# A change to a kernel

A Trainium2 kernel in raw Bass for eight cores. Each change is traced through the code before it is run; then its result is given, and at the end why.

## The inputs

From the reference program:

~~~python
D_MODEL = 1024
BATCH = 16
SEQ = 2048
DEPTH = 1
D_FF = 2816
N_HEADS = 8
QK_NOPE_DIM = 64
QK_ROPE_DIM = 32
QK_HEAD_DIM = QK_NOPE_DIM + QK_ROPE_DIM
V_HEAD_DIM = 64
Q_LORA_RANK = 384
KV_LORA_RANK = 256
CONV_DIM = 1024
CONV_WIDTH = 3
ROPE_THETA = 10000.0
Q_BLOCK = 128
NORM_EPS = 1e-6
ATTN_OUT_DIM = N_HEADS * V_HEAD_DIM
N_BRANCHES = 2
IN_SIZES = (Q_LORA_RANK, KV_LORA_RANK, QK_ROPE_DIM, CONV_DIM, CONV_DIM, CONV_DIM, D_MODEL, D_MODEL)
IN_DIM = sum(IN_SIZES)
IN_SPLITS = tuple(int(s) for s in np.cumsum(IN_SIZES)[:-1])
kernel_name = "hybrid_mla_shortconv_macaron_block"
def setup_inputs(seed: int = 0) -> dict:
    key = jax.random.key(seed)
    ks = jax.random.split(key, 32)
    def w(k, shape, fan_in):
        return jax.random.normal(k, shape, jnp.float32) * fan_in ** -0.5
    def gain(k, n):
        return 1.0 + 0.02 * jax.random.normal(k, (n,), jnp.float32)
    positions = jnp.broadcast_to(jnp.arange(SEQ, dtype=jnp.int32)[None, :], (BATCH, SEQ))
    return {
        "x": jax.random.normal(ks[0], (BATCH, SEQ, D_MODEL), jnp.float32),
        "positions": positions,
        "ffn1_norm": gain(ks[1], D_MODEL),
        "ffn1_w_gate": w(ks[2], (D_MODEL, D_FF), D_MODEL),
        "ffn1_w_up": w(ks[3], (D_MODEL, D_FF), D_MODEL),
        "ffn1_w_down": w(ks[4], (D_FF, D_MODEL), D_FF),
        "mix_norm": gain(ks[5], D_MODEL),
        "w_in": w(ks[6], (D_MODEL, IN_DIM), D_MODEL),
        "gate_bias": 0.01 * jax.random.normal(ks[7], (N_BRANCHES * D_MODEL,), jnp.float32),
        "q_a_norm": gain(ks[8], Q_LORA_RANK),
        "w_uq": w(ks[9], (Q_LORA_RANK, N_HEADS * QK_HEAD_DIM), Q_LORA_RANK),
        "kv_a_norm": gain(ks[10], KV_LORA_RANK),
        "w_uk": w(ks[11], (KV_LORA_RANK, N_HEADS * QK_NOPE_DIM), KV_LORA_RANK),
        "w_uv": w(ks[12], (KV_LORA_RANK, N_HEADS * V_HEAD_DIM), KV_LORA_RANK),
        "q_head_norm": gain(ks[13], QK_HEAD_DIM),
        "k_head_norm": gain(ks[14], QK_HEAD_DIM),
        "w_proj_attn": w(ks[15], (ATTN_OUT_DIM, D_MODEL), ATTN_OUT_DIM),
        "conv_w": w(ks[16], (CONV_WIDTH, CONV_DIM), CONV_WIDTH),
        "w_proj_conv": w(ks[17], (CONV_DIM, D_MODEL), CONV_DIM),
        "w_out": w(ks[18], (D_MODEL, D_MODEL), D_MODEL),
        "ffn2_norm": gain(ks[19], D_MODEL),
        "ffn2_w_gate": w(ks[20], (D_MODEL, D_FF), D_MODEL),
        "ffn2_w_up": w(ks[21], (D_MODEL, D_FF), D_MODEL),
        "ffn2_w_down": w(ks[22], (D_FF, D_MODEL), D_FF),
    }
~~~

## The kernel

This version passes the check below. Parts that the changes do not touch are left out, as marked.

~~~python
import math
import numpy as np
import concourse.bass as bass
import concourse.mybir as mybir
from concourse.bass_utils import run_bass_kernel_spmd
F32 = mybir.dt.float32
BF16 = mybir.dt.bfloat16
I32 = mybir.dt.int32
AF = mybir.ActivationFunctionType
ALU = mybir.AluOpType
AX = mybir.AxisListType
NCORES = 8
S = 2048
D = 1024
DFF = 2816
NH = 8
DQK = 96
QL = 384
KVL = 256
TOK = 4096
G = 512
TPG = G // 128
NG = TOK // G
GPS = S // G
NTILE = TOK // 128
NFC = DFF // 128
EPS = 1e-6
NSLOT = 4
SLOTF = 5632
SM_SHIFT = math.sqrt(96.0)
KR = [(0, 4), (4, 11), (11, 22)]
NDELAY = 2
P_G1, P_GM, P_G2 = 0, 8, 16
P_GQ, P_GKV = 24, 27
P_GQH, P_GKH = 29, 125
P_GB = 221
P_CW = 237
P_INVF = 261
P_ID = 277
P_TRI = 405
P_GQC = 533
P_GKC = 534
NPAR = 535
class Dep:
    __slots__ = ("name", "w", "r", "excl")
    def __init__(self, name="", excl=False):
        self.name = name
        self.w = {}
        self.r = {}
        self.excl = excl
class Eng:
    def __init__(self, name):
        self.name = name
        self.sem = None
        self.count = 0
        self.ops = []
        self.known = {}
class FW:
    def __init__(self, nc):
        self.nc = nc
        self.sems = {}
        self.E = {k: Eng(k) for k in ("pe", "act", "dve", "pool", "sp")}
        for k, e in self.E.items():
            if k != "sp":
                e.sem = self.new_sem("e_" + k)
        self.dma_vals = {}
        self.nwaits = 0
        self.nops = 0
    def new_sem(self, name):
        self.sems[name] = self.nc.alloc_semaphore(name)
        return name
    def new_dma_sem(self, name):
        k = self.new_sem("d_" + name)
        self.dma_vals[k] = 0
        return k
    def _collect(self, eng, reads, writes):
        deps = {}
        def add(semk, val):
            if deps.get(semk, 0) < val:
                deps[semk] = val
# ... lines 81 to 99 left out
    def _emit_waits(self, eng, deps):
        for semk, val in deps.items():
            if eng.known.get(semk, 0) >= val:
                continue
            for e2 in self.E.values():
                if e2.sem == semk:
                    assert val <= e2.count, f"wait on unsignaled event {semk} {val}>{e2.count}"
            eng.known[semk] = val
            h = self.sems[semk]
            eng.ops.append(lambda e, h=h, val=val: e.wait_ge(h, val))
            self.nwaits += 1
    @staticmethod
    def _flat(lst):
        out = []
        for d in lst:
            if isinstance(d, (list, tuple)):
                out.extend(FW._flat(d))
            else:
                out.append(d)
        return out
    def op(self, engname, fn, reads=(), writes=(), signal=True):
        eng = self.E[engname]
        reads = self._flat(reads)
        writes = self._flat(writes)
        self._emit_waits(eng, self._collect(eng, reads, writes))
        self.nops += 1
        if signal:
            eng.count += 1
            val = eng.count
            h = self.sems[eng.sem]
            eng.ops.append(lambda e, fn=fn, h=h: fn(e).then_inc(h, 1))
        else:
            val = eng.count + 1
            eng.ops.append(lambda e, fn=fn: fn(e))
        ev = (val, eng.name)
        for d in writes:
            d.w = {eng.sem: ev}
            d.r = {}
        for d in reads:
            if any(d is w_ for w_ in writes):
                continue
            d.r[eng.sem] = ev
        return ev
    def dma(self, issuer, semk, fns, reads=(), writes=()):
        eng = self.E[issuer]
        reads = self._flat(reads)
        writes = self._flat(writes)
        self._emit_waits(eng, self._collect(eng, reads, writes))
        h = self.sems[semk]
        for fn in fns:
            self.dma_vals[semk] += 16
            eng.ops.append(lambda e, fn=fn, h=h: fn(e).then_inc(h, 16))
        ev = (self.dma_vals[semk], "dma:" + semk)
        for d in writes:
            d.w = {semk: ev}
            d.r = {}
        for d in reads:
            if any(d is w_ for w_ in writes):
                continue
            d.r[semk] = ev
        return ev
    def wait(self, engname, reads):
        eng = self.E[engname]
        self._emit_waits(eng, self._collect(eng, self._flat(reads), ()))
    def final_wait(self, engname, semks):
        eng = self.E[engname]
        for semk in semks:
            h = self.sems[semk]
            v = self.dma_vals[semk]
            if v > 0:
                eng.ops.append(lambda e, h=h, v=v: e.wait_ge(h, v))
    def replay(self):
        with self.nc.Block() as block:
            @block.tensor
            def _(e):
                for f in self.E["pe"].ops:
                    f(e)
            @block.scalar
            def _(e):
                for f in self.E["act"].ops:
                    f(e)
            @block.vector
            def _(e):
                for f in self.E["dve"].ops:
                    f(e)
            @block.gpsimd
            def _(e):
                for f in self.E["pool"].ops:
                    f(e)
            @block.sync
            def _(e):
                for f in self.E["sp"].ops:
                    f(e)
FFN_GU = 2 * 8 * 128
FFN_D = NFC * 128
RING = 14336
UQKV = 3 * 768 + 2 * 1024
NWS = 16
def piece_sizes():
# ... lines 199 to 212 left out
    return sz
def stage_order(ng):
    st = [("f1", 0)]
    if ng > 1:
        st.append(("f1", 1))
    for g in range(ng):
        st.append(("mx", g))
        if g >= 1 and g + 1 < ng:
            st.append(("f1", g + 1))
        st.append(("f2", g))
    return st
def pack_weights(inp):
    f32 = np.float32
    def kt(w):
        K, N = w.shape
        return w.reshape(K // 128, 128, N).transpose(1, 0, 2)
# ... lines 229 to 260 left out
    for n, F in sz.items():
# ... lines 262 to 265 left out
    par = np.zeros((128, NPAR), f32)
    def col(v, n):
        return np.asarray(v, f32).reshape(n, 128).T
# ... lines 269 to 288 left out
def build_program(ng=NG, order=None):
    recording = order is None
    order = [] if recording else order
    nc = bass.Bass("TRN2", target_bir_lowering=False)
    sizes = piece_sizes()
    offs = {}
    o = 0
    for n, F in sizes.items():
        offs[n] = o
        o += F
    WTOT = o
    x_d = nc.dram_tensor("x", [NG, 128, 8, G], F32, kind="ExternalInput").ap()
    pos_d = nc.dram_tensor("pos", [128, NTILE], I32, kind="ExternalInput").ap()
    par_d = nc.dram_tensor("par", [128, NPAR], F32, kind="ExternalInput").ap()
    ws_d = nc.dram_tensor("ws", [128, WTOT], F32, kind="ExternalInput").ap()
    out_d = nc.dram_tensor("out", [NG, 128, 8, G], F32, kind="ExternalOutput").ap()
    fw = FW(nc)
    sb = nc.alloc_sbuf_tensor
    op = fw.op
    par = sb("par_sb", [128, NPAR], F32)
    d_parg = Dep("parg")
    d_par = [Dep("par"), d_parg]
    pos_t = sb("pos_sb", [128, NTILE], I32)
    d_pos = Dep("pos")
    identb = sb("identb", [128, 128], BF16)
    d_id = Dep("id")
    trib = sb("trib", [128, 128], BF16)
    d_tri = Dep("tri")
    sinT = sb("sinT", [128, NTILE, 16], F32)
    cosT = sb("cosT", [128, NTILE, 16], F32)
    d_sin, d_cos = Dep("sin"), Dep("cos")
# ... lines 320 to 326 left out
    d_x = [[Dep(f"x{i}_{c}") for c in range(8)] for i in range(2)]
    hTb = [sb(f"hT{i}", [128, 8, G], BF16) for i in range(2)]
    d_hTb = [[Dep(f"hT{i}_{c}") for c in range(8)] for i in range(2)]
    actT = sb("actT", [128, NFC, G], BF16)
    d_act = [Dep(f"act{c}") for c in range(NFC)]
    KT = sb("KT", [128, NH, S], BF16)
    d_KT = [Dep(f"KT{t}") for t in range(S // 128)]
    Vc = sb("Vc", [128, S // 128, NH, 65], BF16)
    d_V = [Dep(f"V{t}") for t in range(S // 128)]
    QT = sb("QT", [128, NH, G], BF16)
    d_QT = [Dep(f"QT{t}") for t in range(TPG)]
    attn_tok = sb("attn_tok", [128, TPG, 512], BF16)
    d_atok = [Dep(f"atok{t}") for t in range(TPG)]
    attnT = sb("attnT", [128, 4, G], BF16)
    d_attnT = [Dep(f"attnT{t}") for t in range(TPG)]
    convT = sb("convT", [128, 8, G], BF16)
    d_conv = [Dep(f"conv{c}") for c in range(8)]
    mrgT = QT
    d_mrg = [Dep(f"mrg{c}") for c in range(8)]
    carry = sb("carry", [128, 8, 2], F32)
    d_carry = [Dep(f"carry{c}") for c in range(8)]
    ring = sb("ring", [128, RING], BF16)
    s_w = [fw.new_dma_sem(f"w{i}") for i in range(NWS)]
    uqkv = sb("uqkv", [128, UQKV], BF16)
    d_uqkv = Dep("uqkv")
    wqv = uqkv[:, 0:2304].rearrange("p (k n) -> p k n", k=3)
    wkv = uqkv[:, 2304:4352].rearrange("p (k n) -> p k n", k=2)
    sqb = [sb(f"sq{i}", [128, G], F32) for i in range(2)]
    d_sq = [Dep(f"sq{i}") for i in range(2)]
    onesB = sb("onesB", [128, 128], BF16)
    d_onesB = Dep("onesB")
    accs = [sb(f"acc{i}", [128, G], F32) for i in range(2)]
    d_accs = [Dep(f"acc{i}") for i in range(2)]
    sqv = [t[:].bitcast(BF16) for t in sqb]
    acc3 = [sqv[0][:, 0:512], sqv[0][:, 512:1024], sqv[1][:, 0:512]]
    d_acc3 = [d_sq[0], d_sq[0], d_sq[1]]
    rbc = sb("rbc", [128, G], F32)
    d_rbc = Dep("rbc")
    rbcv = rbc[:].bitcast(BF16)
# ... lines 366 to 387 left out
    def act_view(c0, nch, dtype, n):
        ap = actT[:, c0:c0 + nch, :].rearrange("p a b -> p (a b)")
        if dtype == F32:
            ap = ap.bitcast(F32)
        return ap[:, 0:n], [d_act[c] for c in range(c0, c0 + nch)]
    conv_f = convT[:].rearrange("p a b -> p (a b)")
    SQ = conv_f[:, 0:3072].bitcast(F32).rearrange("p (h d) -> p h d", h=16)
# ... lines 395 to 407 left out
    for i in range(4):
        a_, d_ = act_view(18 + i, 1, BF16, 512)
        pt.append(a_)
        d_pt.append(d_)
    rec = sb("rec", [128, 4], F32)
# ... lines 413 to 415 left out
    d_xcs = [units[0][1], units[1][1]]
    zb = [units[2][0], units[3][0]]
    d_zb = [units[2][1], units[3][1]]
    ubv = [act_view(8 + 3 * i, 3, F32, 514) for i in range(2)]
    ub = [u[0] for u in ubv]
    d_ub = [u[1] for u in ubv]
    sa = [units[0][0], units[1][0]]
    d_sa = [units[0][1], units[1][1]]
# ... lines 424 to 438 left out
    pools = {}
    banks = [nc.alloc_psum_tensor(f"bank{i}", [128, 512], F32) for i in range(8)]
    d_bank = [Dep(f"bank{i}", excl=True) for i in range(8)]
    ALLB = tuple(range(8))
    def psum(pool=ALLB):
        i = pools.get(pool, 0)
        pools[pool] = i + 1
        i = pool[i % len(pool)]
        return banks[i], d_bank[i]
    def bview(bank):
        return bank[:].bitcast(BF16).rearrange("p (a b) -> p a b", a=8)
    s_set = fw.new_dma_sem("set")
    s_uq = fw.new_dma_sem("uq")
    s_xin = [[fw.new_dma_sem(f"xin{i}_{c}") for c in range(8)] for i in range(2)]
    s_xout = [[fw.new_dma_sem(f"xout{i}_{c}") for c in range(8)] for i in range(2)]
    ws = {"next": 0, "use": 0, "head": 0, "live": [], "old": [], "held": []}
    wdep = {}
    def w_fill(limit=None):
        while ws["next"] < (len(order) if limit is None else limit):
            i = ws["next"]
            F = sizes[order[i]]
            off = ws["head"]
            if off + F > RING:
                off = 0
            for (a, b, j) in ws["live"]:
                if a < off + F and off < b:
                    return
            if i >= NWS and any(j <= i - NWS for (_, _, j) in ws["live"]):
                return
            kill = [e for e in ws["old"] if e[0] < off + F and off < e[1]]
            ws["old"] = [e for e in ws["old"] if not (e[0] < off + F and off < e[1])]
            extra = [wdep[j] for (_, _, j) in kill]
            if i >= NWS:
                extra.append(wdep[i - NWS])
            d = Dep(f"wp{i}")
            wdep[i] = d
            wo_ = offs[order[i]]
            fw.dma("pool", s_w[i % NWS],
                   [lambda e, off=off, wo_=wo_, F=F: e.dma_start(out=ring[:, off:off + F], in_=ws_d[:, wo_:wo_ + F])],
                   writes=[d] + extra)
            ws["live"].append((off, off + F, i))
            ws["next"] += 1
            ws["head"] = off + F
    def w_release(i):
        for e in ws["live"]:
            if e[2] == i:
                ws["live"].remove(e)
                ws["old"].append(e)
                return
    def w_get(name, keep=()):
        if recording:
            order.append(name)
            return ring[:, 0:sizes[name]], Dep("none")
        i = ws["use"]
        ws["use"] += 1
        assert order[i] == name, (order[i], name)
        for (hn, hi) in list(ws["held"]):
            if hn not in keep:
                w_release(hi)
                ws["held"].remove((hn, hi))
        w_fill()
        assert i in wdep, ("weight piece not issued", name)
        ws["held"].append((name, i))
        off = [e[0] for e in ws["live"] if e[2] == i][0]
        return ring[:, off:off + sizes[name]], wdep[i]
    def rsqrt_small(dst, d_dst, src, d_src, n, mul):
        ra = n_ra[:, 0:n]
        op("act", lambda e: e.activation(out=ra, in_=src, func=AF.Ln, scale=mul, bias=epsT[:]),
           reads=[d_src, d_epsT], writes=[d_nra])
        op("act", lambda e: e.activation(out=dst, in_=ra, func=AF.Exp, scale=-0.5), reads=[d_nra], writes=[d_dst])
    def norm_sq(xb, c, ai=0):
        dst, d_dst = (accs[ai], d_accs[ai]) if c == 0 else (sqb[c % 2], d_sq[c % 2])
        op("act", lambda e: e.activation(out=dst[:], in_=xres[xb][:, c, :], func=AF.Square),
           reads=[d_x[xb][c]], writes=[d_dst])
    def norm_add(c, ai=0):
        acc, d_acc = accs[ai], d_accs[ai]
        b = c % 2
        op("dve", lambda e: e.tensor_tensor(out=acc[:], in0=acc[:], in1=sqb[b][:], op=ALU.add),
           reads=[d_acc, d_sq[b]], writes=[d_acc])
    def norm_stat(xb, c, ai=0):
        norm_sq(xb, c, ai)
        if c > 0:
            norm_add(c, ai)
    def gain_only(xb, hb, gcol, c, eng, d_g):
        g_ = par[:, gcol + c:gcol + c + 1]
        if eng == "act":
            op("act", lambda e: e.activation(out=hTb[hb][:, c, :], in_=xres[xb][:, c, :], func=AF.Copy, scale=g_),
               reads=[d_x[xb][c], d_g], writes=[d_hTb[hb][c]])
        else:
            op("dve", lambda e: e.tensor_scalar(out=hTb[hb][:, c, :], in0=xres[xb][:, c, :], scalar1=g_, scalar2=None, op0=ALU.mult),
               reads=[d_x[xb][c], d_g], writes=[d_hTb[hb][c]])
    def ln_table():
        op("act", lambda e: e.activation(out=n_ra[:, 0:1], in_=epsT[:], func=AF.Ln), reads=[d_epsT], writes=[d_nra])
    def rms_of(pb, dpb):
        op("act", lambda e: e.activation(out=rbc[:], in_=pb[:], func=AF.Ln, bias=epsT[:]),
           reads=[dpb, d_epsT], writes=[d_rbc])
        op("act", lambda e: e.activation(out=rbc[:], in_=rbc[:], func=AF.Exp, scale=-0.5),
           reads=[d_rbc], writes=[d_rbc])
    def norm_direct(pb, dpb):
        op("pe", lambda e: e.matmul(pb[:], lhsT=onesD[:], rhs=accs[0][:], start=True, stop=False),
           reads=[d_ones, d_accs[0]], writes=[dpb], signal=False)
        op("pe", lambda e: e.matmul(pb[:], lhsT=onesD[:], rhs=sqb[1][:], start=False, stop=True),
           reads=[d_ones, d_sq[1]], writes=[dpb])
        rms_of(pb, dpb)
    def norm_finish(pool):
        pb, dpb = psum(pool)
        for i in range(3):
            op("pe", lambda e, i=i: e.matmul(pb[:], lhsT=onesB[:], rhs=acc3[i], start=(i == 0), stop=(i == 2)),
               reads=[d_onesB, d_acc3[i]], writes=[dpb], signal=(i == 2))
        rms_of(pb, dpb)
    def norm_split(ai=0, parts=None):
        acc, d_acc = accs[ai], d_accs[ai]
        p3, d3 = (acc3, d_acc3) if parts is None else parts
        op("dve", lambda e: e.tensor_copy(out=p3[0], in_=acc[:]), reads=[d_acc], writes=[d3[0]])
        op("dve", lambda e: e.tensor_tensor(out=acc[:], in0=acc[:], in1=p3[0], op=ALU.subtract),
           reads=[d_acc, d3[0]], writes=[d_acc])
        op("dve", lambda e: e.tensor_copy(out=p3[1], in_=acc[:]), reads=[d_acc], writes=[d3[1]])
        op("dve", lambda e: e.tensor_tensor(out=p3[2], in0=acc[:], in1=p3[1], op=ALU.subtract),
           reads=[d_acc, d3[1]], writes=[d3[2]])
    if ng > 1:
        hTb.append(KT[:, :, S - G:S])
        d_hTb.append([[Dep(f"hT2_{c}"), d_KT[12:16]] for c in range(8)])
    hN = KT[:, :, S // 2:S // 2 + G]
    d_hN = [Dep(f"hN{c}") for c in range(8)]
    d_KTn = d_KT[8:12]
    def norm_apply(xb, hb, gcol, c):
        dst, d_dst = (hN, [d_hN[c]] + (d_KTn if c == 0 else [])) if hb is None else (hTb[hb], [d_hTb[hb][c]])
        op("dve", lambda e: e.scalar_tensor_tensor(out=dst[:, c, :], in0=xres[xb][:, c, :],
                                                    scalar=par[:, gcol + c:gcol + c + 1], in1=rbc[:],
                                                    op0=ALU.mult, op1=ALU.mult),
           reads=[d_x[xb][c], d_rbc, d_par], writes=d_dst)
    FB, AB = (0, 1, 2, 3), (4, 5, 6, 7)
    def ffn(xb, hb, f, sched, stats_after=False, tail_store=None, cold=None):
        hT, d_hT = hTb[hb], d_hTb[hb]
        def gu_mm(parts, ks, h_, d_h, last=()):
            for k in ks:
                for (a_, wv, dw, pb, dpb) in parts:
                    op("pe", lambda e, k=k, a_=a_, wv=wv, pb=pb: e.matmul(pb[:], lhsT=wv[:, a_, k, :], rhs=h_[:, k, :],
                                                                          start=(k == 0), stop=(k == 7)),
                       reads=[dw, d_h[k], last if k == 7 else ()], writes=[dpb], signal=(k == 7))
        def gu_ev(c, bg, dbg, bu, dbu):
            b = c % 2
            op("act", lambda e: e.activation(out=sg[b][:], in_=bg[:], func=AF.Silu), reads=[dbg], writes=[d_sg[b]])
            op("dve", lambda e: e.tensor_tensor(out=actT[:, c, :], in0=sg[b][:], in1=bu[:], op=ALU.mult),
               reads=[d_sg[b], dbu], writes=[d_act[c]])
            for t in sched.get(c, ()):
                t()
        def scaled_ev(c, part, bg, dbg, bu, dbu):
            b = c % 2
            if part != 1:
                op("dve", lambda e: e.tensor_tensor(out=sg[b][:], in0=bg[:], in1=rbc[:], op=ALU.mult),
                   reads=[dbg, d_rbc], writes=[d_sg[b]])
                op("act", lambda e: e.activation(out=sg[b][:], in_=sg[b][:], func=AF.Silu), reads=[d_sg[b]], writes=[d_sg[b]])
                op("dve", lambda e: e.tensor_tensor(out=sqb[b][:], in0=bu[:], in1=rbc[:], op=ALU.mult),
                   reads=[dbu, d_rbc], writes=[d_sq[b]])
            if part != 0:
                op("dve", lambda e: e.tensor_tensor(out=actT[:, c, :], in0=sg[b][:], in1=sqb[b][:], op=ALU.mult),
                   reads=[d_sg[b], d_sq[b]], writes=[d_act[c]])
        def parts_of(c, bks=None, keep=()):
            wt, dw = w_get(f"{f}gu{c}", keep=keep)
            wv = wt.rearrange("p (a k m) -> p a k m", a=2, k=8)
            return [(a_, wv, dw) + (psum(FB) if bks is None else (banks[bks[a_]], d_bank[bks[a_]])) for a_ in range(2)]
# ... lines 601 to 655 left out
    def latents(hb, g):
        gi = g % GPS
        tile0 = g * TPG
        hT, d_hT = hTb[hb], d_hTb[hb]
        ST = {}
# ... lines 661 to 679 left out
        def lat_stat():
            ps, dps = psum((6,))
            ST["ss"] = (ps, dps)
            for n in range(8):
                p3, d3 = (acc3, d_acc3) if n < 4 else (acc3k, d_acc3k)
                tt = n % 4
                for i in range(3):
                    op("pe", lambda e, n=n, i=i, p3=p3, tt=tt: e.matmul(ps[:, n:n + 1], lhsT=p3[i][:, tt * 128:(tt + 1) * 128],
                                                                        rhs=onecB[:], start=(n == 0 and i == 0), stop=(n == 7 and i == 2),
                                                                        skip_group_check=True),
                       reads=[d3[i], d_onecB], writes=[dps], signal=(n == 7 and i == 2))
        def kr_pe():
            wt, dw = w_get("kr")
            wv = wt.rearrange("p (k m) -> p k m", k=8)
            pl, dpl = psum((7,))
            for tt in range(TPG):
                for k in range(8):
                    op("pe", lambda e, k=k, tt=tt: e.matmul(pl[:, tt * 32:(tt + 1) * 32], lhsT=hT[:, k, tt * 128:(tt + 1) * 128],
                                                            rhs=wv[:, k, :], start=(k == 0), stop=(k == 7)),
                       reads=[dw, d_hT[k]], writes=[dpl], signal=(tt == TPG - 1 and k == 7))
            op("dve", lambda e: e.tensor_copy(out=krf[:], in_=pl[:, 0:128].rearrange("p (t d) -> p t d", t=TPG)),
               reads=[dpl], writes=[d_krf])
        def lat_fin():
            ps, dps = ST["ss"]
            rsqrt_small(rl[:, 0:8], d_rl, ps[:, 0:8], dps, 8, 1.0 / KVL)
            b4 = [128, TPG, 32]
            kb_ = rt[0].rearrange("p (t d) -> p t d", t=TPG)
            op("dve", lambda e: e.tensor_tensor(out=kb_, in0=krf[:], in1=par[:, None, P_GKH + 64:P_GKH + 96].broadcast_to(b4),
                                                 op=ALU.mult), reads=[d_krf, d_par], writes=d_rt[0])
            cs, sn = cosT[:, tile0:tile0 + TPG, :], sinT[:, tile0:tile0 + TPG, :]
            tm = [rt[1][:, i * 64:(i + 1) * 64].rearrange("p (t d) -> p t d", t=TPG) for i in range(2)]
            tm += [rt[2][:, i * 64:(i + 1) * 64].rearrange("p (t d) -> p t d", t=TPG) for i in range(2)]
            rope(kbr[:, :, 0:16], kbr[:, :, 16:32], kb_[:, :, 0:16], kb_[:, :, 16:32], cs, sn, tm,
                 [d_rt[1], d_rt[1], d_rt[2], d_rt[2]], [d_rt[0], d_cos, d_sin], [d_kbr])
# ... lines 714 to 745 left out
        def t_stat(tt):
            op("dve", lambda e: e.tensor_reduce(out=ssh[:, 0:16], in_=SQ[:], axis=AX.X, op=ALU.add), reads=[d_SQ], writes=[d_ssh])
            rsqrt_small(rh[:, 0:16], d_rh, ssh[:, 0:16], d_ssh, 16, 1.0 / DQK)
        def t_q(tt):
# ... lines 750 to 760 left out
            op("dve", lambda e: e.tensor_tensor(out=qr_t[:], in0=qr_t[:],
                                                 in1=par[:, None, P_GQH + 64:P_GQH + 96].broadcast_to([128, NH, 32]), op=ALU.mult),
               reads=[d_qr, d_par], writes=[d_qr])
            cosb = cosT[:, gt_, None, :].broadcast_to([128, NH, 16])
            sinb = sinT[:, gt_, None, :].broadcast_to([128, NH, 16])
# ... lines 766 to 780 left out
        def t_tr(tt):
            st = gi * TPG + tt
            tsl = slice(tt * 128, (tt + 1) * 128)
            tq, d_tq = psum(AB)
# ... lines 785 to 792 left out
            op("dve", lambda e: e.tensor_scalar(out=QT[0:96, :, tsl], in0=tqv[0:96, :, :],
                                                 scalar1=par[0:96, P_GQC:P_GQC + 1], scalar2=None, op0=ALU.mult),
               reads=[d_tq, d_par], writes=[d_QT[tt]])
            op("act", lambda e: e.activation(out=KT[0:96, :, st * 128:(st + 1) * 128], in_=tkv[0:96, :, :], func=AF.Copy,
                                              scale=par[0:96, P_GKC:P_GKC + 1]),
               reads=[d_tk, d_par], writes=[d_KT[st]])
        return lat_pe, lat_stat, kr_pe, lat_fin, t_mm, t_stat, t_q, t_k, t_tr
    def latent_sched(xb, hb, g, norm):
        lat_pe, lat_stat, kr_pe, lat_fin, t_mm, t_stat, t_q, t_k, t_tr = latents(hb, g)
        L = lambda f, *a: (lambda: f(*a))
        sc = {4: [L(lat_pe, 0), L(lat_pe, 1)],
# ... lines 804 to 807 left out
        if norm:
            sc[0] = [L(norm_split, 1)]
            sc[1] = [L(norm_finish, (4, 5))]
            sc[2] = [L(norm_apply, xb, hb, P_GM, c) for c in range(5)]
            sc[3] = [L(norm_apply, xb, hb, P_GM, c) for c in range(5, 8)]
        for tt in range(TPG):
            s0 = 9 + 5 * tt
            for i, f in ((0, t_mm), (1, t_stat), (2, t_q), (3, t_k)):
                sc.setdefault(s0 + i, []).append(L(f, tt))
            sc.setdefault(s0 + 5, []).append(L(t_tr, tt))
        return sc
    def rope(dst1, dst2, t1, t2, cosb, sinb, tmp, d_tmp, reads, writes, eng="dve"):
        a, b_, c_, d_ = tmp
        da, db, dc, dd = d_tmp
        op(eng, lambda e: e.tensor_tensor(out=a, in0=t1, in1=cosb, op=ALU.mult), reads=reads, writes=[da])
        op(eng, lambda e: e.tensor_tensor(out=b_, in0=t2, in1=sinb, op=ALU.mult), reads=reads, writes=[db])
        op(eng, lambda e: e.tensor_tensor(out=c_, in0=t1, in1=sinb, op=ALU.mult), reads=reads, writes=[dc])
        op(eng, lambda e: e.tensor_tensor(out=d_, in0=t2, in1=cosb, op=ALU.mult), reads=reads, writes=[dd])
        op(eng, lambda e: e.tensor_tensor(out=dst1, in0=a, in1=b_, op=ALU.subtract), reads=[da, db], writes=writes)
        op(eng, lambda e: e.tensor_tensor(out=dst2, in0=c_, in1=d_, op=ALU.add), reads=[dc, dd], writes=writes)
    SB_, OB_, CB_ = (0, 1, 2), (3, 4), (5, 6, 7)
    def mixer(xb, hb, g, side_m4):
        gi = g % GPS
        hT, d_hT = hTb[hb], d_hTb[hb]
        dq = []
        def conv_stream():
            for u in range(24):
                c, i_ = u // 3, u % 3
                b = c % 2
                if i_ == 0:
                    wt, dw = w_get(f"conv{c}")
                    wv = wt.rearrange("p (k i m) -> p k i m", k=8, i=3)
                    cb = []
                if i_ == 1:
                    while dq:
                        dq.pop(0)()
                cb.append(psum(CB_))
                pb_, dpb_ = cb[i_]
                wi = (0, 2, 1)[i_]
                for k in range(8):
                    op("pe", lambda e, k=k, wv=wv, pb_=pb_, wi=wi: e.matmul(pb_[:], lhsT=wv[:, k, wi, :], rhs=hT[:, k, :],
                                                                           start=(k == 0), stop=(k == 7)),
                       reads=[dw, d_hT[k]], writes=[dpb_], signal=(k == 7))
                    if k == 7 and i_ == 0:
                        if gi <= 1:
                            op("act", lambda e, b=b, pb_=pb_: e.activation(out=xcs[b][:], in_=pb_[:], func=AF.Copy),
                               reads=[dpb_], writes=[d_xcs[b]])
                        else:
                            op("dve", lambda e, b=b, pb_=pb_: e.tensor_copy(out=xcs[b][:], in_=pb_[:]), reads=[dpb_], writes=[d_xcs[b]])
                    elif k == 7 and i_ == 1:
                        conv_gate(c, b, cb)
                    elif k == 7 and i_ == 2:
                        dq.append(lambda c=c, b=b, pb_=pb_, dpb_=dpb_: op("dve", lambda e: e.tensor_tensor(
                            out=convT[:, c, :], in0=pb_[:], in1=zb[b][:], op=ALU.mult), reads=[dpb_, d_zb[b]], writes=[d_conv[c]]))
                    yield
        def conv_gate(c, b, cb):
            pg, dpg = cb[1]
            cw0 = P_CW + c * 3
            if gi == 0:
                op("dve", lambda e: e.memset(ub[b][:, 0:2], 0.0), writes=[d_ub[b]])
            else:
                op("dve", lambda e: e.tensor_copy(out=ub[b][:, 0:2], in_=carry[:, c, :]), reads=[d_carry[c]], writes=[d_ub[b]])
            op("dve", lambda e: e.tensor_tensor(out=ub[b][:, 2:514], in0=pg[:], in1=xcs[b][:], op=ALU.mult),
               reads=[dpg, d_xcs[b]], writes=[d_ub[b]])
            dq.append(lambda: op("dve", lambda e: e.tensor_copy(out=carry[:, c, :], in_=ub[b][:, 512:514]),
                                 reads=[d_ub[b]], writes=[d_carry[c]]))
            dq.append(lambda: op("dve", lambda e: e.tensor_scalar(out=zb[b][:], in0=ub[b][:, 0:512],
                                                                   scalar1=par[:, cw0:cw0 + 1], scalar2=None, op0=ALU.mult),
                                 reads=[d_ub[b], d_par], writes=[d_zb[b]]))
            for k_ in (1, 2):
                dq.append(lambda k_=k_: op("dve", lambda e: e.scalar_tensor_tensor(
                    out=zb[b][:], in0=ub[b][:, k_:k_ + 512], scalar=par[:, cw0 + k_:cw0 + k_ + 1], in1=zb[b][:],
                    op0=ALU.mult, op1=ALU.add), reads=[d_ub[b], d_par, d_zb[b]], writes=[d_zb[b]]))
        qb = gi
        nkt = 4 * qb + 4
        sc = 1.0 / math.sqrt(DQK)
        steps = [(h, kt) for h in range(NH) for kt in range(nkt)]
        st_state = {}
        def emit_S(si):
            h, kt = steps[si]
            jmin = max(0, kt - 4 * qb)
            c0 = jmin * 128
            n = 512 - c0
            ps, dps = psum(SB_)
            op("pe", lambda e: e.matmul(ps[:, 0:n], lhsT=KT[0:96, h, kt * 128:(kt + 1) * 128], rhs=QT[0:96, h, c0:512],
                                        start=True, stop=True),
               reads=[d_KT[kt]] + d_QT[jmin:], writes=[dps])
            pb = si % 4
            op("act", lambda e: e.activation(out=pt[pb][:, 0:n], in_=ps[:, 0:n], func=AF.Exp, scale=sc, bias=negM[:]),
               reads=[dps, d_negM], writes=[d_pt[pb]])
            if kt >= 4 * qb:
# ... lines 899 to 901 left out
        LOOK = 3
        nxt = 0
        i_ = pools.get(AB, 0)
        free = [AB[(i_ + n) % 4] for n in range(2)]
        pools[CB_] = [n for n in range(3) if CB_[n] in free][0]
        conv = conv_stream()
        cm = 0
        ns = len(steps)
        for si, (h, kt) in enumerate(steps):
            if si == 0:
                while cm < 5:
# ... lines 913 to 916 left out
                nxt = 3
            while cm < 192 and (cm < 12 or cm * (ns - 3) < si * 192):
                next(conv)
                cm += 1
            while nxt < ns and nxt <= si + LOOK:
                emit_S(nxt)
                nxt += 1
            for _ in range(1 if ns >= 64 else 2):
                if dq:
                    dq.pop(0)()
            pb, jmin = st_state.pop(si)
            ob = OB_[h % 2]
            Ob, dOb = banks[ob], d_bank[ob]
            Ov = Ob[:, 0:260].rearrange("p (j d) -> p j d", j=4)
            for j in range(jmin, 4):
                last = (kt == 4 * qb + j)
                op("pe", lambda e, j=j, jmin=jmin, pb=pb, kt=kt, h=h, Ov=Ov, last=last: e.matmul(
                    Ov[:, j, :], lhsT=pt[pb][:, (j - jmin) * 128:(j - jmin + 1) * 128], rhs=Vc[:, kt, h, :],
                    start=(kt == 0 and j == 0), stop=last, skip_group_check=True),
                   reads=[d_pt[pb], d_V[kt]], writes=[dOb], signal=(j == 3))
            if kt == nkt - 1:
# ... lines 938 to 941 left out
        for _ in conv:
            pass
        while dq:
            dq.pop(0)()
        def attn_tr():
            for j in range(TPG):
                tb_, d_tb = psum(ALLB)
                tv = bview(tb_)
                for fc in range(4):
                    op("pe", lambda e, j=j, fc=fc, tv=tv: e.transpose(out=tv[:, fc, :], in_=attn_tok[:, j, fc * 128:(fc + 1) * 128],
                                                                     identity=identb[:]),
                       reads=[d_atok[j], d_id], writes=[d_tb], signal=(fc == 3))
                op("act", lambda e, j=j, tv=tv: e.activation(out=attnT[:, :, j * 128:(j + 1) * 128], in_=tv[:, 0:4, :], func=AF.Copy),
                   reads=[d_tb], writes=[d_attnT[j]])
        pools[ALLB] = 0
        for c in range(8):
# ... lines 958 to 963 left out
            for k in range(8):
                op("pe", lambda e, k=k, wv=wv, pga=pga: e.matmul(pga[:], lhsT=wv[:, 12 + k, :], rhs=hT[:, k, :],
                                                                 start=(k == 0), stop=(k == 7)),
                   reads=[dw, d_hT[k]], writes=[dpga], signal=(k == 7))
            op("act", lambda e, b=b, c=c, pga=pga: e.activation(out=sa[b][:], in_=pga[:], func=AF.Sigmoid,
                                                                 bias=par[:, P_GB + c:P_GB + c + 1]),
               reads=[dpga, d_par], writes=[d_sa[b]])
            for k in range(8):
                op("pe", lambda e, k=k, wv=wv, pgb=pgb: e.matmul(pgb[:], lhsT=wv[:, 20 + k, :], rhs=hT[:, k, :],
                                                                 start=(k == 0), stop=(k == 7)),
                   reads=[dw, d_hT[k]], writes=[dpgb], signal=(k == 7))
            if c == 0:
                attn_tr()
            op("act", lambda e, b=b, c=c, pgb=pgb: e.activation(out=sbb[b][:], in_=pgb[:], func=AF.Sigmoid,
                                                                 bias=par[:, P_GB + 8 + c:P_GB + 9 + c]),
               reads=[dpgb, d_par], writes=[d_sbb[b]])
            for k in range(8):
                op("pe", lambda e, k=k, wv=wv, pyb=pyb: e.matmul(pyb[:], lhsT=wv[:, k, :], rhs=convT[:, k, :],
# ... lines 982 to 992 left out
            op("dve", lambda e, b=b, c=c: e.tensor_tensor(out=mrgT[:, c, :], in0=m1[b][:], in1=m2[b][:], op=ALU.add),
               reads=[d_m1[b], d_m2[b]], writes=[d_mrg[c]] + (d_QT if c == 0 else []))
            for t in side_m4.get(c, ()):
                t()
        def wo_mm(c, ks, wv, dw, po, dpo):
            for k in ks:
                op("pe", lambda e, k=k: e.matmul(po[:], lhsT=wv[:, k, :], rhs=mrgT[:, k, :], start=(k == 0), stop=(k == 7)),
                   reads=[dw, d_mrg[k]] + (d_QT if c == 7 and k == 7 else []), writes=[dpo], signal=(k == 7))
        def wo_ev(c, po, dpo):
            op("dve", lambda e: e.tensor_tensor(out=xres[xb][:, c, :], in0=po[:], in1=xres[xb][:, c, :], op=ALU.add),
               reads=[dpo, d_x[xb][c]], writes=[d_x[xb][c]])
            for t in side_m4.get(8 + c, ()):
                t()
        WB = (4, 5, 6, 7, 0, 1, 6, 0)
# ... lines 1007 to 1014 left out
            wo_ev(c, po, dpo)
        for c in range(3, 8):
            wt, dw = w_get(f"wo{c}")
            wv = wt.rearrange("p (k m) -> p k m", k=8)
            po, dpo = banks[WB[c]], d_bank[WB[c]]
            wo_mm(c, range(8), wv, dw, po, dpo)
            wo_ev(c, po, dpo)
        pools[FB] = 1
    def load_x(g, c):
        xb = g % 2
        fw.dma("sp", s_xin[xb][c], [lambda e: e.dma_start(out=xres[xb][:, c, :], in_=x_d[g, :, c, :])], writes=[d_x[xb][c]])
    def store_x(g, c):
        xb = g % 2
        fw.dma("sp", s_xout[xb][c], [lambda e: e.dma_start(out=out_d[g, :, c, :], in_=xres[xb][:, c, :])], reads=[d_x[xb][c]])
    s_parg = fw.new_dma_sem("parg")
    s_tr = fw.new_dma_sem("tr")
    load_x(0, 0)
    fw.dma("sp", s_parg, [lambda e: e.dma_start(out=par[:, 0:P_GQH], in_=par_d[:, 0:P_GQH])], writes=[d_parg])
    for c in range(1, 8):
        load_x(0, c)
    fw.dma("sp", s_set, [lambda e: e.dma_start(out=par[:, P_GQH:NPAR], in_=par_d[:, P_GQH:NPAR]),
                         lambda e: e.dma_start(out=pos_t[:], in_=pos_d[:, :])], writes=[d_par[0], d_pos])
    op("dve", lambda e: e.memset(hTb[1][:, 0, :], 0.0), writes=[d_hTb[1][0]])
    op("dve", lambda e: e.memset(epsT[:], EPS), writes=[d_epsT])
    op("dve", lambda e: e.memset(onesD[:], 1.0 / D), writes=[d_ones])
    op("dve", lambda e: e.memset(onesB[:], 1.0 / D), writes=[d_onesB])
    op("dve", lambda e: e.memset(onecB[:], 1.0), writes=[d_onecB])
    op("dve", lambda e: e.memset(Vc[:, :, :, 64:65], 1.0), writes=d_V)
    for i in range(20):
        op("pe", lambda e: e.matmul(banks[7][:], lhsT=hTb[1][:, 0, 0:128], rhs=hTb[1][:, 0, :], start=True, stop=True),
           reads=[d_hTb[1][0]], writes=[d_bank[7]])
    if not recording:
        w_fill(1)
        fw.wait("pool", [d_x[0][2]])
        w_fill(2)
        fw.wait("pool", [d_x[0][6]])
        w_fill()
    ln_table()
    for c in range(8):
        gain_only(0, 0, P_G1, c, "dve" if c % 2 else "act", d_parg)
        norm_sq(0, c)
        if 1 < c:
            norm_add(c - 1)
    op("dve", lambda e: e.tensor_copy(out=identb[:], in_=par[:, P_ID:P_ID + 128]), reads=[d_par], writes=[d_id])
    op("dve", lambda e: e.tensor_copy(out=trib[:], in_=par[:, P_TRI:P_TRI + 128]), reads=[d_par], writes=[d_tri])
    op("dve", lambda e: e.memset(negM[:], -SM_SHIFT), writes=[d_negM])
    op("dve", lambda e: e.tensor_copy(out=posf[:], in_=pos_t[:]), reads=[d_pos], writes=[d_posf])
    TWO_PI = 2.0 * math.pi
    C1 = 6.28125
    C2 = TWO_PI - C1
    def angles():
        op("dve", lambda e: e.tensor_tensor(out=tA[:], in0=posf[:, :, None].broadcast_to([128, NTILE, 16]),
                                             in1=par[:, None, P_INVF:P_INVF + 16].broadcast_to([128, NTILE, 16]), op=ALU.mult),
           reads=[d_posf, d_par], writes=d_tA)
    def reduce_angle(shift):
        op("dve", lambda e: e.tensor_scalar(out=tB[:], in0=tA[:], scalar1=shift, scalar2=None, op0=ALU.add),
           reads=d_tA, writes=d_tB)
        op("dve", lambda e: e.tensor_scalar(out=tI[:], in0=tB[:], scalar1=1.0 / TWO_PI, scalar2=None, op0=ALU.mult),
           reads=d_tB, writes=d_tI)
        op("dve", lambda e: e.tensor_copy(out=tC[:], in_=tI[:]), reads=d_tI, writes=d_tC)
        op("dve", lambda e: e.scalar_tensor_tensor(out=tB[:], in0=tC[:], scalar=-C1, in1=tB[:], op0=ALU.mult, op1=ALU.add),
           reads=[d_tC, d_tB], writes=d_tB)
        op("dve", lambda e: e.scalar_tensor_tensor(out=tB[:], in0=tC[:], scalar=-C2, in1=tB[:], op0=ALU.mult, op1=ALU.add),
           reads=[d_tC, d_tB], writes=d_tB)
        op("dve", lambda e: e.tensor_scalar(out=tB[:], in0=tB[:], scalar1=-3.1415925, scalar2=3.1415925, op0=ALU.max, op1=ALU.min),
           reads=d_tB, writes=d_tB)
    def sine(dst, d_dst):
        op("act", lambda e: e.activation(out=dst[:], in_=tB[:], func=AF.Sin), reads=d_tB, writes=[d_dst])
    def load_uqkv():
        fw.dma("pool", s_uq, [lambda e: e.dma_start(out=uqkv[:], in_=ws_d[:, offs["uqkv"]:offs["uqkv"] + UQKV])],
               writes=[d_uqkv])
    def merged(*ds):
        out = {}
        for d in ds:
            for k, v in d.items():
                out.setdefault(k, []).extend(v)
        return out
    L = lambda f, *a: (lambda: f(*a))
    stages = stage_order(ng)
    hb_of = {st: i % 2 for i, st in enumerate(stages)}
    if ng > 1:
        hb_of[("mx", 1)] = 2
    def plain_norm(xb, hb, gcol, stats, pool=AB):
        sc = {}
        n = 0
        if stats:
            for c in range(8):
                sc[c // 2] = sc.get(c // 2, []) + [L(norm_stat, xb, c)]
            n = 4
        sc[n] = sc.get(n, []) + [norm_split]
        sc[n + 1] = [L(norm_finish, pool)]
        for c in range(8):
            sc[n + 2 + c // 2] = sc.get(n + 2 + c // 2, []) + [L(norm_apply, xb, hb, gcol, c)]
        return sc
    for i, (kind, g) in enumerate(stages):
        xb = g % 2
        hb = hb_of[(kind, g)]
        nk, ng_ = stages[i + 1] if i + 1 < len(stages) else (None, None)
        if nk is not None:
            nhb = hb_of[(nk, ng_)]
        if kind == "mx":
            if nk == "f1":
                sm_ = plain_norm(ng_ % 2, nhb, P_G1, True, (0,))
            else:
                sm_ = {}
                for c in range(8):
                    sm_[8 + c] = [L(gain_only, xb, nhb, P_G2, c, "act", d_par), L(norm_sq, xb, c)]
                    if c > 1:
                        sm_[8 + c].append(L(norm_add, c - 1))
                sm_[15].append(ln_table)
                if g + 1 < ng:
                    sm_[0] = [L(norm_split, 1)]
                    sm_[1] = [L(norm_finish, (0,))]
                    for c in range(8):
                        sm_.setdefault(2 + c // 2, []).append(L(norm_apply, (g + 1) % 2, 2, P_GM, c))
            mixer(xb, hb, g, sm_)
            continue
        if nk == "mx" and kind == "f1" and ng_ == g:
            sched = {}
        elif nk == "mx":
            sched = latent_sched(ng_ % 2, nhb, ng_, stages[i - 1] != ("mx", g))
        elif nk == "f2":
            sched = plain_norm(ng_ % 2, nhb, P_G2, True)
        elif nk == "f1":
            sched = plain_norm(ng_ % 2, nhb, P_G1, True)
        else:
            sched = {}
        cold = (P_G1, 8) if i == 0 else (P_G2, 4) if kind == "f2" and stages[i - 1] == ("mx", g) else None
        if i == 0:
            if ng > 1:
                nsched = {16 + n: t for n, t in sched.items()}
                for c in range(8):
                    def lx(c=c):
                        fw.wait("sp", [d_act[4 + 3 * c // 2]])
                        load_x(1, c)
                    nsched[4 + 3 * c // 2] = nsched.get(4 + 3 * c // 2, []) + [lx]
                sched = nsched
            for n, t in ((8, angles), (9, L(reduce_angle, 0.0)), (11, L(sine, sinT, d_sin)),
                         (12, L(reduce_angle, 0.5 * math.pi)), (14, L(sine, cosT, d_cos)), (26, load_uqkv)):
                sched[n] = sched.get(n, []) + [t]
        if kind == "f1":
            ffn(xb, hb, "f1", sched, stats_after=True, cold=cold)
        else:
            def tail(c, g=g):
                store_x(g, c)
                if g == ng - 1 and c == 3:
                    for i in range(16):
                        fw.dma("sp", s_tr, [lambda e, i=i: e.dma_start_transpose(out=KT[:, i // 2, (i % 2) * 128:(i % 2) * 128 + 128],
                                                                                 in_=hTb[0][:, 0, 128:256])],
                               reads=[d_hTb[0][0]] if i == 0 else [], writes=d_KT if i == 0 else [])
                if c == 7 and g + 2 < ng:
                    for c_ in range(8):
                        load_x(g + 2, c_)
            ffn(xb, hb, "f2", sched, tail_store=tail, cold=cold)
    if recording:
        return order
    fw.final_wait("sp", [s for l in s_xout for s in l] + [s_tr])
    assert ws["use"] == len(order)
    fw.replay()
    return nc, WTOT, fw
_CACHE = {}
def kernel(**inputs):
    x = np.asarray(inputs["x"], np.float32)
    positions = np.asarray(inputs["positions"], np.int32)
    if "nc" not in _CACHE:
        _CACHE["nc"] = build_program(order=build_program())
    nc, WTOT, fw = _CACHE["nc"]
    ws = pack_weights(inputs)
    assert ws.shape == (128, WTOT), (ws.shape, WTOT)
    par = pack_params(inputs)
    in_maps = []
    for c in range(NCORES):
        xc = x[2 * c:2 * c + 2].reshape(NG, G, 8, 128).transpose(0, 3, 2, 1)
        pc = np.ascontiguousarray(positions[2 * c:2 * c + 2].reshape(NTILE, 128).T)
        in_maps.append({"x": np.ascontiguousarray(xc), "pos": pc, "par": par, "ws": ws})
    res = run_bass_kernel_spmd(nc, in_maps, core_ids=list(range(NCORES)))
    out = np.stack([np.asarray(r["out"], np.float32).transpose(0, 3, 2, 1).reshape(2, S, D) for r in res.results], axis=0)
    return out.reshape(16, S, D)
~~~

## The check

Each version is built for the chip and then run in the instruction-level simulator with its race detector on. The run must end, and the outputs must be finite and agree with the reference within bounds. A version can fail by a data race, a semaphore race, a deadlock, NaN or inf, wrong values, a read of memory that it has not written, or a refusal by the build. The simulator fills memory that was never written with NaN and refuses most reads of bytes that still belong to an earlier tile. The race detector takes semaphore waits and drains, with what follows from them, as order. Queue order serves between TensorE's matmuls and transposes, except in the row-tile case below; on another engine it does not order a compute instruction's write after an earlier compute instruction's read, whatever the distance. It also counts as data races, when nothing orders them, two engines on one PSUM bank and 32-partition quadrant, reads included; two matmuls from different row tiles of one tiling mode into one bank and quadrant; and two Pool instructions in which different Q7 cores both read or both write the same 16 partitions, the cores being counted from each operand's start partition. A wait on an engine's compute instruction covers its earlier compute instructions. Most reads of SBUF or PSUM bytes last written under another tensor's name are refused, padding included.

## Change 1, to the kernel above

~~~diff
--- before.py
+++ after.py
@@ -301,6 +301,7 @@
     pos_d = nc.dram_tensor("pos", [128, NTILE], I32, kind="ExternalInput").ap()
     par_d = nc.dram_tensor("par", [128, NPAR], F32, kind="ExternalInput").ap()
     ws_d = nc.dram_tensor("ws", [128, WTOT], F32, kind="ExternalInput").ap()
+    scr_d = nc.dram_tensor("wscr", [128, WTOT], BF16, kind="Internal").ap()
     out_d = nc.dram_tensor("out", [NG, 128, 8, G], F32, kind="ExternalOutput").ap()
     fw = FW(nc)
     sb = nc.alloc_sbuf_tensor
@@ -451,6 +452,16 @@
     s_uq = fw.new_dma_sem("uq")
     s_xin = [[fw.new_dma_sem(f"xin{i}_{c}") for c in range(8)] for i in range(2)]
     s_xout = [[fw.new_dma_sem(f"xout{i}_{c}") for c in range(8)] for i in range(2)]
+    copy_at = {n: (0, 1, 1, 2)[i % 4] for i, n in enumerate(sizes)}
+    seen = {}
+    occ = []
+    for n in order:
+        occ.append(seen.get(n, 0))
+        seen[n] = occ[-1] + 1
+    s_cp = [fw.new_dma_sem(f"cp{i}") for i in range(8)]
+    d_cp = [Dep(f"cp{i}") for i in range(8)]
+    d_scr = {n: Dep("scr_" + n) for n in sizes}
+    ncp = [0]
     ws = {"next": 0, "use": 0, "head": 0, "live": [], "old": [], "held": []}
     wdep = {}
     def w_fill(limit=None):
@@ -473,9 +484,14 @@
             d = Dep(f"wp{i}")
             wdep[i] = d
             wo_ = offs[order[i]]
-            fw.dma("pool", s_w[i % NWS],
-                   [lambda e, off=off, wo_=wo_, F=F: e.dma_start(out=ring[:, off:off + F], in_=ws_d[:, wo_:wo_ + F])],
-                   writes=[d] + extra)
+            if occ[i] > copy_at[order[i]]:
+                fw.dma("sp", s_w[i % NWS],
+                       [lambda e, off=off, wo_=wo_, F=F: e.dma_start(out=ring[:, off:off + F], in_=scr_d[:, wo_:wo_ + F])],
+                       reads=[d_scr[order[i]]], writes=[d] + extra)
+            else:
+                fw.dma("pool", s_w[i % NWS],
+                       [lambda e, off=off, wo_=wo_, F=F: e.dma_start(out=ring[:, off:off + F], in_=ws_d[:, wo_:wo_ + F])],
+                       writes=[d] + extra)
             ws["live"].append((off, off + F, i))
             ws["next"] += 1
             ws["head"] = off + F
@@ -500,6 +516,12 @@
         assert i in wdep, ("weight piece not issued", name)
         ws["held"].append((name, i))
         off = [e[0] for e in ws["live"] if e[2] == i][0]
+        if occ[i] == copy_at[name] and seen[name] > occ[i] + 1:
+            k = ncp[0] % 8
+            ncp[0] += 1
+            wo_, F = offs[name], sizes[name]
+            fw.dma("sp", s_cp[k], [lambda e: e.dma_start(out=scr_d[:, wo_:wo_ + F], in_=ring[:, off:off + F])],
+                   reads=[wdep[i]], writes=[d_scr[name], d_cp[k]])
         return ring[:, off:off + sizes[name]], wdep[i]
     def rsqrt_small(dst, d_dst, src, d_src, n, mul):
         ra = n_ra[:, 0:n]
@@ -826,7 +848,7 @@
         op(eng, lambda e: e.tensor_tensor(out=dst1, in0=a, in1=b_, op=ALU.subtract), reads=[da, db], writes=writes)
         op(eng, lambda e: e.tensor_tensor(out=dst2, in0=c_, in1=d_, op=ALU.add), reads=[dc, dd], writes=writes)
     SB_, OB_, CB_ = (0, 1, 2), (3, 4), (5, 6, 7)
-    def mixer(xb, hb, g, side_m4):
+    def mixer(xb, hb, g, side_m4, gload):
         gi = g % GPS
         hT, d_hT = hTb[hb], d_hTb[hb]
         dq = []
@@ -836,6 +858,8 @@
                 b = c % 2
                 if i_ == 0:
                     wt, dw = w_get(f"conv{c}")
+                    if gload is not None:
+                        load_x(gload, c)
                     wv = wt.rearrange("p (k i m) -> p k i m", k=8, i=3)
                     cb = []
                 if i_ == 1:
@@ -871,9 +895,13 @@
                reads=[dpg, d_xcs[b]], writes=[d_ub[b]])
             dq.append(lambda: op("dve", lambda e: e.tensor_copy(out=carry[:, c, :], in_=ub[b][:, 512:514]),
                                  reads=[d_ub[b]], writes=[d_carry[c]]))
-            dq.append(lambda: op("dve", lambda e: e.tensor_scalar(out=zb[b][:], in0=ub[b][:, 0:512],
-                                                                   scalar1=par[:, cw0:cw0 + 1], scalar2=None, op0=ALU.mult),
-                                 reads=[d_ub[b], d_par], writes=[d_zb[b]]))
+            if gi == 0:
+                op("act", lambda e: e.activation(out=zb[b][:], in_=ub[b][:, 0:512], func=AF.Copy, scale=par[:, cw0:cw0 + 1]),
+                   reads=[d_ub[b], d_par], writes=[d_zb[b]])
+            else:
+                dq.append(lambda: op("dve", lambda e: e.tensor_scalar(out=zb[b][:], in0=ub[b][:, 0:512],
+                                                                       scalar1=par[:, cw0:cw0 + 1], scalar2=None, op0=ALU.mult),
+                                     reads=[d_ub[b], d_par], writes=[d_zb[b]]))
             for k_ in (1, 2):
                 dq.append(lambda k_=k_: op("dve", lambda e: e.scalar_tensor_tensor(
                     out=zb[b][:], in0=ub[b][:, k_:k_ + 512], scalar=par[:, cw0 + k_:cw0 + k_ + 1], in1=zb[b][:],
@@ -1027,7 +1055,6 @@
         xb = g % 2
         fw.dma("sp", s_xout[xb][c], [lambda e: e.dma_start(out=out_d[g, :, c, :], in_=xres[xb][:, c, :])], reads=[d_x[xb][c]])
     s_parg = fw.new_dma_sem("parg")
-    s_tr = fw.new_dma_sem("tr")
     load_x(0, 0)
     fw.dma("sp", s_parg, [lambda e: e.dma_start(out=par[:, 0:P_GQH], in_=par_d[:, 0:P_GQH])], writes=[d_parg])
     for c in range(1, 8):
@@ -1127,7 +1154,7 @@
                     sm_[1] = [L(norm_finish, (0,))]
                     for c in range(8):
                         sm_.setdefault(2 + c // 2, []).append(L(norm_apply, (g + 1) % 2, 2, P_GM, c))
-            mixer(xb, hb, g, sm_)
+            mixer(xb, hb, g, sm_, g + 1 if 1 <= g and g + 1 < ng else None)
             continue
         if nk == "mx" and kind == "f1" and ng_ == g:
             sched = {}
@@ -1157,18 +1184,10 @@
         else:
             def tail(c, g=g):
                 store_x(g, c)
-                if g == ng - 1 and c == 3:
-                    for i in range(16):
-                        fw.dma("sp", s_tr, [lambda e, i=i: e.dma_start_transpose(out=KT[:, i // 2, (i % 2) * 128:(i % 2) * 128 + 128],
-                                                                                 in_=hTb[0][:, 0, 128:256])],
-                               reads=[d_hTb[0][0]] if i == 0 else [], writes=d_KT if i == 0 else [])
-                if c == 7 and g + 2 < ng:
-                    for c_ in range(8):
-                        load_x(g + 2, c_)
             ffn(xb, hb, "f2", sched, tail_store=tail, cold=cold)
     if recording:
         return order
-    fw.final_wait("sp", [s for l in s_xout for s in l] + [s_tr])
+    fw.final_wait("sp", [s for l in s_xout + [s_cp] for s in l])
     assert ws["use"] == len(order)
     fw.replay()
     return nc, WTOT, fw
~~~

### Trace

1. The hunks in order.
- A new DRAM tensor `scr_d`, name "wscr", `[128, WTOT]` BF16, kind Internal.
- New tables `copy_at`, `seen`, `occ`; eight semaphores `s_cp`; Deps `d_cp` and `d_scr`; a counter `ncp`.
- `w_fill`: a piece with `occ[i] > copy_at[...]` is loaded on "sp" from `scr_d`, all others on "pool" from `ws_d`; both use `s_w[i % NWS]` and `ring`.
- `w_get`: on the chosen occurrence an sp DMA copies `ring[:, off:off+F]` to `scr_d`.
- `mixer` gains `gload`; `load_x(gload, c)` runs at each conv piece.
- `conv_gate`: for `gi == 0` the first tap moves to ScalarE.
- `s_tr`, the 16 transposing DMAs, and the tail's `load_x(g + 2, c_)` go; `final_wait` takes `s_cp`.

2. Scratch tensor. Ring and scratch are both BF16, so neither sp DMA casts; the DMA page of the Trainium skill reserves casting for GpSimd, and the fp32-to-bf16 loads stay on "pool". Both sides are `[128, F]` with a contiguous last dim.

3. Tables. While recording, `order` is empty when `occ` is built and `w_get` returns before touching it. In the second build `order` is full. For `copy_at` = 0, occurrence 0 loads on pool and is copied, and 1 onward loads on sp. For 1, occurrences 0 and 1 are pool. For 2, occurrences 0 to 2 are pool. `seen[name] > occ[i] + 1` drops a copy only where no later load exists.

4. Could a scratch read be emitted before its copy? The load is emitted in a prefetch, the copy at `w_get`. The prefetch window is at most `RING` = 14336 columns. The next use of an `f1gu` piece is a full stage away: 22 pieces of `FFN_GU` = 2048 make 45056 columns. A conv or wo piece returns only in the next mixer. For the printed names the copy comes first, and `reads=[d_scr[order[i]]]` makes sp wait for its full increment. `piece_sizes` and part of `ffn` are left out.

5. Semaphores of the copies. Copy n and copy n+8 share `s_cp[k]`; `writes=[d_scr[name], d_cp[k]]` makes the later one wait for the earlier. `s_w` is shared by two issuers, but `extra.append(wdep[i - NWS])` puts the earlier landing, and readers recorded on that Dep, before the next increment. No two increments are in flight on one of them.

6. x loads. The stage order is f1 0, f1 1, mx 0, f2 0, mx 1, f1 2, f2 1, mx 2, and so on. `gload` is 2 in mx 1, a middle case is 5 in mx 4, and the last is 7 in mx 6. Group g+1 goes into buffer (g+1)%2, which group g-1 held; f2 g-1 was emitted before mx g, and its `store_x` read is on `d_x`, so the load waits for it. First consumers are `plain_norm` tasks in `side_m4`, after `for _ in conv: pass`. The order holds.

7. conv_gate. With `gi == 0` the ACT op reads `ub[b]` and writes `zb[b]`, both in SBUF, under `d_ub`, `d_par`, `d_zb`. It is emitted at once, not through `dq`. Could it overwrite `zb[b]` before the product of c-2 has used it? That product is appended at i_ = 2 of c-2 and drained by the `while dq` at i_ = 1 of c-1 at the latest. Its read of `d_zb[b]` is recorded by then, so ACT waits. The taps `k_` 1 and 2 come later and wait for ACT.

8. Removed transposes. They wrote `KT` after its last use, and the only `s_tr` wait goes with them. Every `s_xout` and `s_cp` is still waited for at the end.

9. Ring reuse under two issuers. The lines are `kill = [e for e in ws["old"] if e[0] < off + F and off < e[1]]`, followed by removal of the whole entry from `ws["old"]`, even when the new piece covers only part of it. A second piece placed in the rest of that entry gets no Dep of it. With one issuer the first piece's wait stood earlier in the same pool queue and held the second too. Does that still hold when the first is on pool and the second on sp, or the reverse? `eng.known` and the waits belong to one engine, and nothing makes sp wait for pool's waits.

10. The mixer gives numbers. Conv pieces have 3·8·128 = 3072 columns. The merge piece is indexed up to `wv[:, 20 + k, ...]`, which is 28·128 = 3584. The wo pieces have 8·128 = 1024. The merge piece's `w_get` line is left out, but its size follows from the index. Since 4·3584 = 14336, the eight merge pieces wrap at least once and then sit at 0, 3584, 7168 and 10752. Call them mg0 to mg7. wo0 starts at mg4's slot, base s (if mg7 ends at 14336, it wraps to 0). wo0, wo1, wo2 take s to s+3072, all inside mg4. wo3 takes s+3072 to s+4096 and enters mg5's slot. wo4 to wo6 lie inside mg5's slot (the same holds modulo the ring).

11. Waits. wo0 kills mg4 and waits for its PE readers. wo1 and wo2 find mg4 gone from `old`; their only extra is piece i-16, which for wo1 is conv1. wo3 kills mg5; wo4 to wo6 find it gone.

12. Issuers in mx 1, occurrence 1: sp where `copy_at` is 0, pool otherwise, so one in four consecutive names in `sizes` is sp. If wo0 is sp, wo1 is on pool and unprotected. If wo1 or wo2 is sp, wo0 on pool holds the wait and that one is unprotected. If wo3 is sp, it holds mg5's wait and wo4 to wo6 on pool are unprotected. Every phase leaves an uncovered write. This assumes the wo names stand together in `sizes`, whose lines are left out; other orders also mix issuers.

13. Does another route order the write? Take wo1 on pool after wo0 on sp. Pool's latest PE wait for a merge slot concerns mg3 or earlier. Piece conv1 is older than mg4. An sp copy waits for landings of pieces already fetched, not for PE's reads of mg4. The weight write and the matmul reads of mg4 are unordered.

14. The copies widen the hole. In f1 of group 1 the 2048-column gu slots give way to `FFN_D` = 2816 pieces if the down pieces have that size. A gu piece is then straddled by two loads; a matmul wait on the next gu covers PE's reads but not the straddled piece's `s_cp` read. Whether that meets a mixed pair first depends on `sizes`. It is the same kind of fault.

15. Weighing. Scratch order, x loads, the ACT tap and the removed transposes close. No wait targets an event emitted later, so no cycle appears. The forecast is a data race on `ring`: a weight DMA from one queue overwrites a released piece whose matmul or copy reads only the other queue waited for. Wrong values could follow from it, but the unordered pair would be met first.

Verdict before the run: it fails with a data race (chance of passing: 6 in 100).

### Result

The version failed with a data race.

~~~text
RaceCondition: Single-core race (core 0)
WRITE(ring) without proper synchronization with prior op READ(ring) which is PE instruction #343, but this WRITE is only synchronized with PE instructions through #342. The current op is SDMA packets on HWDGE queue of SP (qSPDynamicHW) engines 0,1,2,3,4,5,6,7,8,9,10,11,12,13,14,15 (#26 on engine 0).
Prior Instruction I-460 :  PE Matmult out=[dt.float32@bank1_set:[[512, 128], [1, 512]]] in=[dt.bfloat16@KT_set+1024:[[16384, 128], [1, 512]], dt.bfloat16@ring_set+12288:[[14336, 128], [1, 128]]] start_tensor_calc=True stop_tensor_calc=False tile_size=(128, 128) tile_position=(0, 0) 
Current Instruction I-31166 :  SP DMACopy out=[dt.bfloat16@ring_set+11264:[[14336, 128], [1, 2048]]] in=[dt.bfloat16@wscr_set:[[206336, 128], [1, 2048]]] queue=qSPDynamicHW mode=Copy oob_is_err=True cce_op=AluOpType.bypass single_packet=False ant_dge_precooked=True  update:S[d_w14]+=16
~~~

## Trying a fix

Step 9 found this. Piece 30, likely f1gu0 (semaphore w14), is written on SP to 11264-13312. The pool load of 8448-11264 had already removed the whole 10496-13312 entry from `old`. PE #343 reads the earlier gu slot at 12288; SP's waits reach only #342.

~~~diff
--- before.py
+++ after.py
@@ -478,5 +478,6 @@
                 return
             kill = [e for e in ws["old"] if e[0] < off + F and off < e[1]]
-            ws["old"] = [e for e in ws["old"] if not (e[0] < off + F and off < e[1])]
+            ws["old"] = [(a, b, j) for (s, t, j) in ws["old"]
+                         for (a, b) in ((s, min(t, off)), (max(s, off + F), t)) if a < b]
             extra = [wdep[j] for (_, _, j) in kill]
             if i >= NWS:
~~~

Each uncovered remainder keeps its piece number, so a later load on either queue waits for the load that took the other part, and that load waited for PE and copy readers. Piece 30 thus waits behind the 8448-11264 load. All added waits target events emitted earlier, so no cycle or space arises. The remaining risk is a second fault hidden so far, in the scratch order or in left-out lines such as `_collect`. Chance of passing: 83 in 100.

The patched version stopped with an error in the simulator.

~~~text
RuntimeError: Attempt to update semaphore #118 d_w14 but it's being used by a software dma
~~~

### A second try, on top of the first

The run shows the first fault gone: piece 30's write is no longer reported, and a second fault that it hid appears on the same DMA. `s_w[i % NWS]` gives pieces 14 and 30 the semaphore w14. Piece 14 is an early gu piece, loaded on pool by software DMA; piece 30 is the first scratch load, issued on SP as a hardware-queue DMA. The simulator refuses such an update on a semaphore that a software DMA uses, ordered or not. Step 5 judged only the ordering. The change's `fw.dma("sp", s_w[i % NWS], ...)` set it off, and other residues mix the same way in either direction. The repair must give each kind of DMA its own semaphores. The printed `s_cp`, `s_xin`, `s_xout`, `s_set` and `s_parg` serve only SP, `s_uq` only pool.

~~~diff
--- before.py
+++ after.py
@@ -460,4 +460,5 @@
         seen[n] = occ[-1] + 1
     s_cp = [fw.new_dma_sem(f"cp{i}") for i in range(8)]
+    s_wh = [fw.new_dma_sem(f"wh{i}") for i in range(NWS)]
     d_cp = [Dep(f"cp{i}") for i in range(8)]
     d_scr = {n: Dep("scr_" + n) for n in sizes}
@@ -487,5 +488,5 @@
             wo_ = offs[order[i]]
             if occ[i] > copy_at[order[i]]:
-                fw.dma("sp", s_w[i % NWS],
+                fw.dma("sp", s_wh[i % NWS],
                        [lambda e, off=off, wo_=wo_, F=F: e.dma_start(out=ring[:, off:off + F], in_=scr_d[:, wo_:wo_ + F])],
                        reads=[d_scr[order[i]]], writes=[d] + extra)
~~~

Every scratch load now counts on one of 16 SP-only semaphores, and `s_w` stays with pool. The Deps carry the semaphore's name, so readers wait on the right one. The wait on `wdep[i - NWS]` still orders increments across both sets through the intermediate piece. If numbering is consecutive, w14 at #118 leaves room below 256. The risk is a later fault in scratch order or an unseen line. Chance of passing: 84 in 100.

The patched version passed the check.

The pass confirms the two hunks together. The split cures the race; with it alone the run stopped at the refusal of `d_w14`. No chip ran the patched version. A remainder's next load also waits for the landing of the load that took the other part, though only that load's inherited waits are needed. No part of the change is taken back. "Likely f1gu0" and "an early gu piece" lean on left-out lines.

## Why change 1 failed

A load into a ring has to be ordered after the last readers of every byte it overwrites. `w_fill` breaks this when it drops a whole entry from `ws["old"]` after a partial overlap. Before the change these lines were protected by the single issuer: pool had already waited, in order, ahead of the later load.

The second fault has another rule: the simulator refuses a hardware-queue DMA's update of a semaphore that a software DMA uses, however well the two are ordered. Before the change every load on `s_w` was issued on pool, so the kinds never mixed. Separate semaphores cure that and order no ring accesses.

A chip could be harmed by the first fault too. The missing wait is real in the code. By the Trainium skill's page on DMA a semaphore wait happens on the issuing sequencer before dispatch, so a wait in pool's queue does not by itself hold a DMA issued on SP.

The trace in hindsight. The forecast was right. Step 9 decided it: whole-entry removal with two issuers.

Step 9 is false in "nothing makes sp wait for pool's waits": an sp copy waits for a pool landing and inherits what preceded it. Likely the copy of down piece 2 gave the order through the end of f1gu19.

Step 14 names the straddled piece's `s_cp` read: the uncovered read in the message is a PE matmul. Its piece sizes fit the addresses in the message.

Step 10 is false in "the same holds modulo the ring": with s = 10752, wo3 would end at 14848, so it wraps to 0, and wo6 at 3072 to 4096 then runs past 3584 into mg6's slot. wo4 and wo5 still lie inside mg5's slot, so the kind of hole stays.

Steps 10 to 13 found a later pair of the same kind in mixer 1, which the failing run did not reach; the split removes that too. Step 12 guessed at `sizes`, and step 14 left its order open.

Step 5 argued the order of increments on `s_w`, and no run contradicts that order. It missed that one semaphore may not serve both kinds of DMA, so step 15 left a second fault out of its weighing; the first try's run showed it. The patched version still loads the ring from two issuers, so mixed issuers alone are not the fault.

To carry over. When loads into one ring are split between two issuing queues, check that every overwritten byte range still carries its last readers' Dep, since a wait placed earlier on one queue no longer protects the other, and give software and hardware DMAs separate semaphores.
